# A change to a kernel

A Trainium2 kernel in raw Bass. Each change is traced through the code before it is run; then its result is given, and at the end why.

## The inputs

From the reference program:

~~~python
D_MODEL = 1024
BATCH = 1
SEQ = 256
DEPTH = 2
N_MIXERS = 4
N_MEM = 256
EPS = 1e-6
NEG = -1e30
D_FF = ((8 * D_MODEL // 3 + 255) // 256) * 256
POOL_WINDOWS = (2, 4, 8, 16)
POOL_GROUP = D_MODEL // len(POOL_WINDOWS)
NSA_HEADS = 16
NSA_KV_HEADS = 4
NSA_HEAD_DIM = D_MODEL // NSA_HEADS
NSA_CMP_BLOCK = 32
NSA_CMP_STRIDE = 16
NSA_SEL_BLOCK = 64
NSA_N_SELECT = 16
NSA_WINDOW = 512
NSA_CMP_HIDDEN = 4 * NSA_HEAD_DIM
NSA_Q_BLOCK = 64
NSA_KV_WIDTH = NSA_KV_HEADS * NSA_HEAD_DIM
NSA_FORCE = 1e4
NSA_IN_WIDTH = D_MODEL + 6 * NSA_KV_WIDTH + 3 * NSA_HEADS
GLA_HEADS = 4
GLA_DK = D_MODEL // 2 // GLA_HEADS
GLA_DV = D_MODEL // GLA_HEADS
GLA_GATE_RANK = 16
GLA_TAU = 16.0
GLA_CHUNK = 64
GLA_IN_WIDTH = 2 * GLA_HEADS * GLA_DK + 2 * GLA_HEADS * GLA_DV + GLA_GATE_RANK
CONV_WIDTH = 31
XATTN_HEADS = 4
XATTN_HEAD_DIM = D_MODEL // XATTN_HEADS
F32 = jnp.float32
DEPTH_2 = 1
HEAD_DIM = 64
DIFF_HEADS = 4
DIFF_V_DIM = 2 * HEAD_DIM
DSA_HEADS = 4
DSA_LATENT = 128
def setup_inputs(seed=0):
    out = dict(first_inputs(seed))
    for name, value in second_inputs(seed + 1).items():
        if name != "x":
            out[name + "_2"] = value
    return out
def setup_inputs(seed=0):
    import zlib
    import numpy as np
    out = dict(_drawn_inputs(seed))
    spreads = {}
    factors = {'ffn1_norm': 3.989,
     'mix_norm': 3.039,
     'xattn_norm': 8.0,
     'mem_norm': 8.0,
     'ffn2_norm': 5.268,
     'pool_b': 2.711,
     'norm_mix_2': 4.531,
     'gate_b_2': 8.0,
     'diff_lambda_2': 6.101,
     'diff_subln_2': 8.0,
     'dsa_kv_norm_2': 8.0,
     'norm_mlp_2': 3.582}
    for name, (base, spread) in spreads.items():
        noise = np.random.default_rng([zlib.crc32(name.encode()), seed]).standard_normal(out[name].shape)
        drawn = base * np.exp(spread * noise) if base else spread * noise
        out[name] = __import__('jax').numpy.asarray(drawn.astype(out[name].dtype))
    for name, factor in factors.items():
        out[name] = (out[name] * factor).astype(out[name].dtype)
    return out
~~~

## The kernel

This version passes the check below. Parts that the changes do not touch are left out, as marked.

~~~python
import math
from contextlib import ExitStack
import numpy as np
import concourse.bass as bass
from concourse import mybir
F32 = mybir.dt.float32
F32R = mybir.dt.float32r
ALU = mybir.AluOpType
ACT = mybir.ActivationFunctionType
AX = mybir.AxisListType.X
P = 128
D = 1024
S = 256
T = S // P
# ... lines 15 to 23 left out
N_CMP, CMP_BLOCK, CMP_STRIDE, CMP_HID = 15, 32, 16, 256
COLS = dict(aq=0, ak=512, av=1024, bq=1536, bkv=2048, biq=2176, bik=2432, biw=2464,
            cq=2472, ck=2728, cv=2984, g=3240)
N_BUCKETS, MAX_DISTANCE = 32, 128
TOPK = 64
LAM_INIT = 0.8 - 0.6 * math.exp(-0.3 * 0)
POOL_WINDOWS = (2, 4, 8, 16)
C_IDENT, C_FLIP, C_CAUSAL, C_CMP, C_VIS = 0, 128, 256, 512, 544
C_HOT, C_BAND, C_END = 546, 930, 930 + 4 * 384
def constant_table():
    c = np.zeros((P, C_END), np.float32)
    i = np.arange(P)
    c[i, C_IDENT + i] = 1.0
    c[i, C_FLIP + 127 - i] = 1.0
    q, k = i[:, None], i[None, :]
    c[:, C_CAUSAL + 128:C_CAUSAL + 256] = np.where(k <= q, 0.0, NEG)
    n = np.arange(N_CMP)
    for t in range(T):
        end = n * CMP_STRIDE + CMP_BLOCK - 1
        c[:, C_CMP + 16 * t:C_CMP + 16 * t + N_CMP] = np.where(end[None, :] <= 128 * t + q, 0.0, NEG)
    c[:, C_VIS] = i >= CMP_BLOCK - 1
    dist = 255 - np.arange(384)
    half = N_BUCKETS // 2
    nf = np.maximum(dist, 1).astype(np.float32)
    large = half + (np.log(nf / np.float32(half)) / np.float32(math.log(MAX_DISTANCE / half))
                    * np.float32(N_BUCKETS - half)).astype(np.int32)
    bucket = np.where(dist < half, dist, np.minimum(large, N_BUCKETS - 1))
    bucket = np.where(dist < 0, N_BUCKETS, bucket)
    c[bucket, C_HOT + np.arange(384)] = 1.0
    for w, win in enumerate(POOL_WINDOWS):
        for tile, to in ((0, np.arange(S)), (1, np.arange(P, S))):
            frm = tile * P + i
            gap = to[None, :] - frm[:, None]
            cnt = np.minimum(to + 1, win).astype(np.float32)
            m = np.where((gap >= 0) & (gap < win), np.float32(1) / cnt[None, :], 0) - (gap == 0)
            at = C_BAND + 384 * w + 256 * tile
            c[:, at:at + len(to)] = m
    return c
class Uses:
    def __init__(self):
        self.n = [0] * SLOTS
    def next(self, slot):
        self.n[slot] += 1
        return self.n[slot]
class Count:
    def __init__(self):
        self.n = 0
    def next(self, k=1):
        self.n += k
        return self.n
def build(nc, A, out, upto=None):
    ds = bass.ds
    with ExitStack() as ctx:
        def sb(name, shape, dt=F32):
            return ctx.enter_context(nc.sbuf_tensor(name, shape, dt))
        def sem(name):
            return ctx.enter_context(nc.semaphore(name))
        raw = sb("raw", [P, SLOTS, SLAB])
        whi = sb("whi", [P, SLOTS, SLAB], F32R)
        wlo = sb("wlo", [P, SLOTS, SLAB], F32R)
        x = sb("x", [P, T, D])
        xn = sb("xn", [P, T, D])
        aT_hi = sb("aT_hi", [P, KD, S], F32R)
        aT_lo = sb("aT_lo", [P, KD, S], F32R)
        hs = sb("hs", [P, T, 512])
        hT_hi = sb("hT_hi", [P, 4, S], F32R)
        hT_lo = sb("hT_lo", [P, 4, S], F32R)
        gain = sb("gain", [P, 2, D])
        cst = sb("cst", [P, C_HOT])
        area = sb("area", [P, 14000])
        zero = sb("zero", [P, 512], F32R)
        small = sb("small", [P, 64])
        ps = ctx.enter_context(nc.psum_tensor("ps", [P, 8, 512], F32))
        ident = cst[:, C_IDENT:C_IDENT + 128]
        ssq, var, rstd = small[:, 0:2], small[:, 2:4], small[:, 4:6]
        minus_half = small[:, 6:8]
        nmx, den, rec = small[:, 8:14], small[:, 14:20], small[:, 20:26]
        landed = [sem(f"landed{s}") for s in range(SLOTS)]
        hi_ready = [sem(f"hi_ready{s}") for s in range(SLOTS)]
        lo_ready = [sem(f"lo_ready{s}") for s in range(SLOTS)]
# ... lines 104 to 110 stand in the diff
        pool_step, act_step, dve_step = sem("pool_step"), sem("act_step"), sem("dve_step")
        act_evac, dve_evac = sem("act_evac"), sem("dve_evac")
        gate_half, silu_made, hid_made = sem("gate_half"), sem("silu_made"), sem("hid_made")
        hid_turned, hT_hi_made, hT_made = sem("hid_turned"), sem("hT_hi_made"), sem("hT_made")
        scored, maxed, exped, weighed = sem("scored"), sem("maxed"), sem("exped"), sem("weighed")
        probs_turned, probs_kept, pv_done = sem("probs_turned"), sem("probs_kept"), sem("pv_done")
        o_hi, o_kept = sem("o_hi"), sem("o_kept")
        cmp_scored, cmp_centred, cmp_exped, cmp_weighed = (sem(f"cmp_{n}") for n in ("scored", "centred", "exped", "weighed"))
        cmp_turned, cmp_kept = sem("cmp_turned"), sem("cmp_kept")
        cmp_hid_turned, cmp_hid_kept = sem("cmp_hid_turned"), sem("cmp_hid_kept")
        pos_in, w2_in, gelu_made, cmp_made = (sem(n) for n in ("pos_in", "w2_in", "gelu_made", "cmp_made"))
        cond_in, cond_made = sem("cond_in"), sem("cond_made")
        ada_landed, ada_used, ada_out = ([sem(f"{n}{b}") for b in range(2)] for n in ("ada_landed", "ada_used", "ada_out"))
        ada_in, ada_summed, ones_made = sem("ada_in"), sem("ada_summed"), sem("ones_made")
        hot_in, dist_made, dist_out, skew_in = (sem(n) for n in ("hot_in", "dist_made", "dist_out", "skew_in"))
        lam_summed, row_in, gate_b_in, bias_turned = (sem(n) for n in ("lam_summed", "row_in", "gate_b_in", "bias_turned"))
        summed, powered, index_scored, lat_kept = (sem(n) for n in ("summed", "powered", "index_scored", "lat_kept"))
        branch_done, branch_kept, mask_row = sem("branch_done"), sem("branch_kept"), sem("mask_row")
        stored, relu_made, index_read = sem("stored"), sem("relu_made"), sem("index_read")
        kT = area[:, 0:2048].rearrange("p (k s) -> p k s", k=KD)
        vm = area[:, 2048:4096].rearrange("p (t d) -> p t d", t=T)
        qT = area[:, 4096:6144].rearrange("p (k s) -> p k s", k=KD)
        PT = area[:, 6144:8192]
        pool_b = area[:, 6144:7168]
        pool_s = area[:, 7168:8192]
        band = area[:, 8192:8192 + 4 * 384].rearrange("p (w c) -> p w c", w=4)
        xnf = xn[:, :, :].rearrange("p t n -> p (t n)")
        hsf = hs[:, :, :].rearrange("p t n -> p (t n)")
        Pb = [xnf[:, 512 * b:512 * b + 512] for b in range(3)]
        ksT = area[:, 6144:7168].rearrange("p (g s) -> p g s", g=4)
        kwT = area[:, 7168:8192].rearrange("p (g s) -> p g s", g=4)
        vs = area[:, 8192:8704].rearrange("p (t n) -> p t n", t=T)
        vw = area[:, 8704:9216].rearrange("p (t n) -> p t n", t=T)
        gates = area[:, 9216:9312].rearrange("p (t n) -> p t n", t=T)
        blk = area[:, 9344:11264].rearrange("p (v j g n) -> p v j g n", v=2, j=16, g=4)
        nsaP = [area[:, 9344 + 2048 * b:11392 + 2048 * b].rearrange("p (r n) -> p r n", r=4) for b in range(2)]
        nsaPc = [a.rearrange("p (r n) -> p r n", r=4) for a in (area[:, 13440:13952], hsf[:, 512:1024])]
        cmpP = hsf[:, 0:512].rearrange("p (t h n) -> p t h n", t=T, h=NSA_H)[:, :, :, 0:N_CMP]
        cmp_max, cmp_rec = (xnf[:, c:c + 32].rearrange("p (t h) -> p t h", t=T) for c in (1888, 1920))
        pos_rows, posT = hsf[0:32, 0:128], hsf[:, 128:160]
        hidT = hsf[:, 160:400].rearrange("p (v h n) -> p v h n", v=2, h=2)
        cmp_pieces = ((0, 900 + P), (900 + P, 1920 - 900 - P))
        hid_rows = [xnf[0:4 * N_CMP, 256 * v:256 * v + 256] for v in range(2)]
        w2k = hsf[:, 400:656].rearrange("p (h n) -> p h n", h=2)
        w2v = hsf[:, 656:784].rearrange("p (h n) -> p h n", h=2)
        kcT = xnf[:, 1568:1628]
        vcmp = xnf[0:15, 1628:1884]
        aTf_hi = aT_hi[:, :, :].rearrange("p k s -> p (k s)")
        aTf_lo = aT_lo[:, :, :].rearrange("p k s -> p (k s)")
        yT = area[:, 0:2048].rearrange("p (k s) -> p k s", k=KD)
        yTf = area[:, 0:2048]
        mod = area[:, 0:3072]
        out_gate = area[:, 2048:3072]
        bgate = area[:, 3072:9216].rearrange("p (t n) -> p t n", t=T)
        aqT = area[:, 9216:10240].rearrange("p (k s) -> p k s", k=4)
        akT = area[:, 10240:11264].rearrange("p (k s) -> p k s", k=4)
        av = area[:, 11264:12288].rearrange("p (t n) -> p t n", t=T)
        bqT = area[:, 9216:10240].rearrange("p (k s) -> p k s", k=4)
        kvn = area[:, 10240:10496].rearrange("p (t n) -> p t n", t=T)
        iqT = area[:, 10496:11008].rearrange("p (k s) -> p k s", k=2)
        ikT = area[:, 11008:11264]
        cqT = area[:, 11264:11776].rearrange("p (k s) -> p k s", k=2)
        ckT = area[:, 11776:12288].rearrange("p (k s) -> p k s", k=2)
        cv = area[:, 12288:12800].rearrange("p (t n) -> p t n", t=T)
        iw = area[:, 12800:12816].rearrange("p (t n) -> p t n", t=T)
        bias = area[:, 12816:13840].rearrange("p (h k) -> p h k", h=4)
        kvT = area[:, 1536:1792]
        w_uv = area[:, 1792:2048].rearrange("p (h e) -> p h e", h=4)
        oA = hsf.rearrange("p (t h e) -> p t h e", t=T, h=4)
        PTd = hsf.rearrange("p (h m q) -> p h m q", h=4, m=2)
        skew = gain[:, 1, :].rearrange("p (h k) -> p h k", h=4)
        PTu = [xnf[:, 1056 + 256 * b:1312 + 256 * b] for b in range(2)]
        o_lat, score_part = xnf[:, 1056:1568], xnf[:, 1568:1824]
        sel = [yT[:, 4:5 + t, P * t:P * t + P] for t in range(T)]
        index_bank = (2, 3, 6, 7)
        work = [xnf[:, 1056:1184], xnf[:, 1184:1440]]
        top8 = [xnf[:, 1824:1832], xnf[:, 1960:1968]]
        subln, kv_gain = xnf[:, 1568:1696], xnf[:, 1832:1960]
        condT = area[:, 13952:13960]
        ada_turns = [(range(0, 2), 1), (range(2, 10), 1), (range(10, 12), 0)]
# ... lines 191 to 213 left out
        def program(e):
            for l in L:
                e.norm(5 * l, mem=True)
# ... lines 217 to 264 left out
        def _(sp):
            uses = Uses()
            stages = Count()
            def slab(slot, halves, n=None):
                if n is None:
                    n = uses.next(slot)
                if not (type(n) is int and n == 1):
                    sp.wait_ge(lo_ready[slot], n - 1)
                for dst, src in halves:
                    sp.dma_start(dst, src).then_inc(landed[slot], 16)
# ... lines 275 to 285 left out
            def ada_slabs(turn):
                w = A["ada_w_2"][0].rearrange("(k p) n -> p k n", p=P)
                for c in ada_turns[turn][0]:
                    for s in range(2):
                        if c == ada_turns[turn][0][0]:
                            sp.wait_ge(lo_ready[2 + s], uses.n[2 + s])
                        else:
                            sp.wait_ge(ada_used[s], c)
                        d = raw[:, 2 + s, :].rearrange("p (k n) -> p k n", k=4)
                        for j in range(2):
                            sp.dma_start(d[:, 2 * j:2 * j + 2, :], w[:, 4 * s + 2 * j:4 * s + 2 * j + 2, 512 * c:512 * c + 512])\
# ... lines 297 to 300 left out
            class Sp:
                def norm(self, m, mem=False, turn=True, keep=False, modulate=False):
                    stages.next()
                def kv(self, l):
                    stages.next()
                    for c in range(4):
                        chunk(A["xattn_w_kv"][l], 512 * c, 512, 2 * (c % 2))
                        if l == 0 and c < T:
                            sp.dma_start(x[:, c, :], A["x"][0, c * P:(c + 1) * P, :]).then_inc(x_in, 16)
                def ffn(self, w_in, w_out):
# ... lines 311 to 325 left out
                    with sp.Fori(1, rounds) as i:
# ... lines 327 to 345 left out
                def project(self, w, gated=False):
                    stages.next()
                    if not gated:
                        for s in range(2):
                            sp.wait_ge(ada_used[s], ada_seen[s])
# ... lines 351 to 355 left out
                    for c in range(2):
                        chunk(w, 512 * c, 512, 2 * c)
                    for c, c0 in enumerate((1024, 1280, 1536, 2048)):
                        chunk(w, c0, 256, 2 * (c % 2))
                    wv = w.rearrange("(k p) n -> p k n", p=P)
                    for s in range(2):
                        d = raw[:, s, :].rearrange("p (k h n) -> p k h n", k=4, h=2)
                        slab(s, [(d[:, :, h, :], wv[:, 4 * s:4 * s + 4, c0:c0 + 256]) for h, c0 in enumerate((1792, 2304))])
                    chunk(w, 2560, 48, 2)
                def nsa_compress(self):
                    stages.next()
                    for v in range(2):
                        w = A["nsa_cmp_w1"][0, v].rearrange("(j p) n -> p j n", p=P)
                        for s in range(2):
                            d = raw[:, 2 * v + s, :].rearrange("p (j n) -> p j n", j=8)
                            slab(2 * v + s, [(d[:, 4 * j:4 * j + 4, :], w[:, 8 * s + 4 * j:8 * s + 4 * j + 4, :])
                                             for j in range(2)])
                def nsa_attend(self):
                    stages.next()
                    chunk(A["nsa_w_o"][0], 0, 512, 0)
                    ada_slabs(1)
                def skip(self, *_):
                    stages.next()
                ada = diff_bias = diff = latent = dsa = skip
                def moba(self):
                    stages.next(2)
                def wide_inputs(self):
                    stages.next()
                    w = A["w_in_2"][0]
                    chunk(w, COLS["g"], 512, 0)
                    pieces(w, [(0, COLS["biq"], 256)] + [(256 + 32 * j, COLS["bik"], 32) for j in range(4)]
                           + [(384, COLS["biw"], 8)], 392, 2)
                    for c in range(1, 6):
                        chunk(w, COLS["g"] + 512 * c, 512, 2 * ((c + 1) % 2))
                    for c, n in enumerate(("aq", "ak", "av"), 7):
                        chunk(w, COLS[n], 512, 2 * (c % 2))
                def sparse_inputs(self):
                    stages.next(2)
                    w = A["w_in_2"][0]
                    chunk(w, COLS["bq"], 512, 0)
                    pieces(w, [(0, COLS["bkv"], P), (P, COLS["cv"], 256)], 384, 2)
                    chunk(w, COLS["cq"], 512, 0)
                def merge(self):
                    stages.next()
                    a = A["w_br_a_2"][0].rearrange("(k p) n -> p k n", p=P)
                    for s in range(2):
                        d = raw[:, s, :].rearrange("p (k n) -> p k n", k=4)
                        slab(s, [(d[:, 2 * j:2 * j + 2, :], a[:, 2 * j:2 * j + 2, 512 * s:512 * s + 512]) for j in range(2)])
                    for s, n in ((2, "w_br_b_2"), (3, "w_br_c_2")):
                        w = A[n][0].rearrange("(k p) n -> p k n", p=P)
                        d = raw[:, s, :].rearrange("p (k n) -> p k n", k=2)
                        slab(s, [(d[:, j:j + 1, :], w[:, j:j + 1, :]) for j in range(2)])
                def mlp(self):
                    stages.next()
                    rounds = 8
                    wi = A["w_ff1_2"][0].rearrange("(k p) n -> p k n", p=P)
                    wo = A["w_ff2_2"][0].rearrange("(k p) n -> p k n", p=P)
                    base = list(uses.n)
                    def up(i):
                        for s in range(2):
                            d = raw[:, s, :].rearrange("p (k n) -> p k n", k=4)
                            slab(s, [(d[:, 2 * j:2 * j + 2, :], wi[:, 4 * s + 2 * j:4 * s + 2 * j + 2, ds(512 * i, 512)])
                                     for j in range(2)], base[s] + i + 1)
                    def down(i, first=2):
                        for s in range(2):
                            d = raw[:, first + s, :].rearrange("p (k n) -> p k n", k=2)
                            slab(first + s, [(d[:, j:j + 1, :], wo[:, ds(4 * i + 2 * s + j, 1), :]) for j in range(2)],
                                 base[2 + s] + i + 1 if first == 2 else None)
                    up(0)
                    with sp.Fori(1, rounds) as i:
                        up(i)
                        down(i - 1)
                    for s in range(4):
                        uses.n[s] += rounds - s // 2
                    down(rounds - 1, 0)
                def end(self):
                    sp.wait_ge(stage_act, stages.n)
                    sp.wait_ge(stage_dve, stages.n)
                def cut(self):
                    if upto != "mix_0":
# ... lines 436 to 441 stand in the diff
                sp.dma_start(out[0, t * P:(t + 1) * P, :], x[:, t, :]).then_inc(stored, 16)
            sp.wait_ge(stored, 16 * T)
        @block.gpsimd
        def _(pool):
            stages, steps = Count(), Count()
            squares = Count()
            def enter():
                if stages.n:
                    pool.wait_ge(stage_act, stages.n)
                    pool.wait_ge(stage_dve, stages.n)
                stages.next()
            def load_gain(m):
                pool.dma_start(gain[:, m % 2, :], gains[m].unsqueeze(0).to_broadcast([P, D])).then_inc(gain_in[m % 2], 16)
            def power(src, dst, n, mean):
                pool.tensor_scalar(var8[:, 0:n], src, 1.0 / mean, EPS, ALU.mult, ALU.add).then_inc(pool_step, 1)
                pool.wait_ge(pool_step, steps.next())
                return pool.tensor_tensor(dst, var8[:, 0:n], minus_half8[:, 0:n], ALU.pow)
            def spread(to, row, done):
                pool.dma_start(to, row.unsqueeze(0).to_broadcast([P, row.shape[0]])).then_inc(done, 16)
            def load_skew(b):
                pool.dma_start(skew, bass.AP(dist_dram.tensor, 4 * 384 * b, [[1, P], [384, 4], [1, S]])).then_inc(skew_in, 16)
            def store_ada(turn):
                cs, buf = ada_turns[turn]
                for c in cs:
                    pool.wait_ge(ada_used[1], c + 1)
                    pool.dma_start(ada_dram[c], ada_acc(c, buf)).then_inc(ada_out[c % 2], 16)
                for b in range(2):
# ... lines 469 to 475 stand in the diff
                    for t in range(T):
                        pool.wait_ge(squared, squares.next())
                        power(ssq[:, t:t + 1], rstd[:, t:t + 1], 1, D).then_inc(rstd_made, 1)
                        pool.wait_ge(rstd_made, 2 * m + t + 1)
                    if m + 1 < len(gains):
                        load_gain(m + 1)
                    self.norms = m + 1
                    if m == 9:
                        self.load_ada(0)
                        pool.dma_start(hot, A["constants"][0:33, C_HOT:C_HOT + 384]).then_inc(hot_in, 16)
                        pool.dma_start(rel[0:32], A["rel_bias_2"]).then_inc(hot_in, 16)
                        pool.memset(rel[32:33], NEG).then_inc(mask_row, 1)
                        pool.wait_ge(mask_row, 1)
                        spread(lam_in, A["diff_lambda_2"][0].rearrange("a d -> (a d)"), hot_in)
                def kv(self, l):
                    enter()
                    if l == 0:
                        pool.dma_start(condT, A["c_2"].rearrange("a (k p) -> p (a k)", p=P), allow_slow_non_contiguous=True)\
                            .then_inc(cond_in, 16)
                def ffn(self, w_in, w_out):
                    enter()
                    if self.norms == 2:
                        pool.dma_start(pool_b, A["pool_b"][0].unsqueeze(0).to_broadcast([P, D])).then_inc(mix_in, 16)
                        pool.dma_start(pool_s, A["pool_scale"][0].unsqueeze(0).to_broadcast([P, D])).then_inc(mix_in, 16)
                        pool.dma_start(area[:, 8192:8192 + 4 * 384], A["constants"][:, C_BAND:C_END]).then_inc(mix_in, 16)
                    if self.norms == 5:
                        load_mem()
                def pool(self):
                    enter()
                def query(self, l):
                    enter()
                def cross(self, l):
                    enter()
                    store_ada(2 * l)
                def project(self, w, gated=False):
                    enter()
                    if gated:
                        self.load_ada(1)
                def load_ada(self, part):
                    pool.dma_start(ada_parts, ada_dram[6 * part:6 * part + 6].rearrange("c p n -> p c n")).then_inc(ada_in, 16)
                    spread(ada_bias, A["ada_b_2"][0][3072 * part:3072 * part + 3072], ada_in)
                def nsa_inputs(self):
                    enter()
                    pool.dma_start(pos_rows, A["nsa_cmp_pos"][0].rearrange("v (j a) d -> (v j) (a d)", a=2))\
                        .then_inc(pos_in, 16)
                    for to, v in ((w2k[:, :, 0:64], 0), (w2k[:, :, 64:128], 0), (w2v, 1)):
                        pool.dma_start(to, A["nsa_cmp_w2"][0, v].rearrange("(h p) n -> p h n", p=P)).then_inc(w2_in, 16)
                def nsa_compress(self):
                    enter()
                def nsa_attend(self):
                    enter()
                    store_ada(1)
                def ada(self, part):
                    enter()
                    pool.memset(ones, 1.0).then_inc(ones_made, 1)
                    pool.wait_ge(ones_made, part + 1)
                    if part == 0:
                        pool.wait_ge(dist_made, 2)
                        pool.dma_start(dist_dram, dist_rows).then_inc(dist_out, 16)
                def wide_inputs(self):
                    enter()
                    for t in range(T):
                        spread(bgate[:, t, :], A["gate_b_2"][0], gate_b_in)
                    pool.wait_ge(dist_out, 16)
                    load_skew(0)
                    spread(subln, A["diff_subln_2"][0], row_in)
                def diff_bias(self):
                    enter()
                def diff(self):
                    enter()
                    load_skew(1)
                def sparse_inputs(self):
                    enter()
                    pool.wait_ge(summed, 1)
                    power(ss8, rstd8, 8, P).then_inc(powered, 1)
                    spread(kv_gain, A["dsa_kv_norm_2"][0], row_in)
                    pool.dma_start(w_uv, A["dsa_w_uv_2"][0].rearrange("h r e -> r h e")).then_inc(row_in, 16)
                    enter()
                def latent(self):
                    enter()
                    load_skew(2)
                    pool.wait_ge(summed, 3)
                    power(ss8[:, 0:2], rstd8[:, 0:2], 2, P).then_inc(powered, 1)
                def dsa(self, t):
                    enter()
                def moba(self):
                    enter()
                    enter()
                def merge(self):
                    enter()
                def mlp(self):
                    enter()
                def end(self):
# ... lines 569 to 575 stand in the diff
            pool.memset(minus_half, -0.5).then_inc(pool_step, 1)
            pool.memset(zero.bitcast(F32)[:, :], 0.0).then_inc(zero_made, 1)
            pool.wait_ge(pool_step, steps.next())
            program(Pool())
        @block.scalar
        def _(act):
            stages, steps, uses, done = Count(), Count(), Uses(), Uses()
            c_sq, c_turned, c_ffn = Count(), Count(), Count()
            units, groups = Count(), Count()
            def enter(updates_x=False):
                if stages.n:
                    act.wait_ge(stage_dve, stages.n)
                    act.wait_ge(stage_act, stages.n)
                stages.next()
                fresh[0] = updates_x
                x_updates.next(int(updates_x))
            fresh, x_updates = [False], Count()
            def leave():
                act.drain().then_inc(stage_act, 1)
            arrived = [0] * SLOTS
            def split(slot, n=None, doubled=False, transfers=2):
                if n is None:
                    n = uses.next(slot)
                if type(n) is int:
                    arrived[slot] += 16 * transfers
                    act.wait_ge(landed[slot], arrived[slot])
                else:
                    act.wait_ge(landed[slot], 32 * n + (arrived[slot] - 32 * uses.n[slot]))
                if not (type(n) is int and n == 1):
                    act.wait_ge(consumed[slot], n - 1)
                to, of = twice(slot) if doubled else (whi[:, slot, :], raw[:, slot, :])
                act.activation(to, of, ACT.Copy).then_inc(hi_ready[slot], 1)
            def chunks(count, evac, doubled=(), transfers=(), after=None):
                for c in range(count):
                    if c + 1 == count and count % 2 == 0:
                        next_slabs()
                    if c + 1 < count:
                        for s in range(2):
                            split(2 * ((c + 1) % 2) + s, doubled=c + 1 in doubled,
                                  transfers=dict(transfers).get(c + 1, 2))
                    pair = 2 * (c % 2)
                    done.next(pair)
                    act.wait_ge(consumed[pair + 1], done.next(pair + 1))
                    evac(c, 4 * (chunk_no.n % 2)).then_inc(act_evac, 1)
                    chunk_no.next()
                    if after:
                        after(c)
            chunk_no = Count()
            def next_slabs():
                for s in range(2):
                    split(s)
            def turned(banks):
                for b in range(banks):
                    act.wait_ge(rows_turned, c_turned.next())
                    t, k = b // 2, 4 * (b % 2)
                    act.activation(aT_hi[:, k:k + 4, t * P:(t + 1) * P],
                                   ps[:, b, :].rearrange("p (k n) -> p k n", k=4), ACT.Copy).then_inc(aT_hi_made, 1)
            class Act:
                def norm(self, m, mem=False, turn=True, keep=False, modulate=False):
                    early = fresh[0]
                    if early:
                        act.wait_ge(x_half, x_updates.n)
                        act.wait_ge(stage_act, stages.n)
                        stages.next()
# ... lines 640 to 651 stand in the diff
                            act.wait_ge(squared, c_sq.n)
                        junk = hs[:, :, :].rearrange("p t n -> p (t n)") if mem else xn[:, t, :]
                        act.activation(junk, src[:, t, :], ACT.Square, accum_out=ssq[:, t:t + 1])\
                           .then_inc(squared, 1)
                        c_sq.next()
                    if m == 0:
                        next_slabs()
                    if turn:
                        turned(4)
                    leave()
                def kv(self, l):
                    enter()
                    def evac(c, b):
                        if c < 2:
                            return act.activation(kT[:, 4 * c:4 * c + 2, :], ps[:, b, :], ACT.Copy)
                        return act.activation(vm[:, 0, 512 * (c - 2):512 * (c - 1)], ps[:, b, :], ACT.Copy)
                    chunks(4, evac)
                    leave()
                def ffn(self, w_in, w_out):
                    enter(updates_x=True)
                    rounds = FF // HI
                    ub, db, fb = list(uses.n), list(done.n), c_ffn.n
                    def first_half(i):
                        act.wait_ge(gate_half, fb + i + 1)
                        act.activation(hs[:, 0, 0:HI], ps[:, 4, 0:HI], ACT.Silu).then_inc(silu_made, 1)
                        act.wait_ge(consumed[1], db[1] + i + 1)
                        act.activation(hs[:, 1, 0:HI], ps[:, 5, 0:HI], ACT.Silu).then_inc(silu_made, 1)
                    def second_half(i):
                        act.wait_ge(hid_turned, fb + i + 1)
                        act.activation(hT_hi[:, 0:2, :], ps[:, 6, :], ACT.Copy).then_inc(hT_hi_made, 1)
                    with act.Fori(0, rounds - 1) as i:
                        split(0, ub[0] + i + 1)
                        first_half(i)
                        split(1, ub[1] + i + 1)
                        second_half(i)
                        split(2, ub[2] + i + 1)
                    for s in range(3):
                        uses.n[s] += rounds - 1
                        arrived[s] += 32 * (rounds - 1)
                    split(3)
                    first_half(rounds - 1)
                    second_half(rounds - 1)
                    for s in range(4):
                        done.n[s] += (rounds, rounds, rounds - 1, 1)[s]
                    next_slabs()
                    c_ffn.next(rounds)
                    leave()
                def pool(self):
                    enter(updates_x=True)
                    act.wait_ge(cond_in, 16)
                    act.activation(condT, condT, ACT.Silu).then_inc(cond_made, 1)
                    split(2)
                    for b in range(4):
                        act.wait_ge(rows_turned, c_turned.next())
                        act.activation(aT_hi[:, 2 * b:2 * b + 2, :], ps[:, b, :], ACT.Copy).then_inc(aT_hi_made, 1)
                    done.next(2)
                    leave()
                def query(self, l):
                    enter()
                    chunks(2, lambda c, b: act.activation(qT[:, 4 * c:4 * c + 2, :], ps[:, b, :], ACT.Copy,
                                                          scale=1.0 / 16))
                    leave()
                def cross(self, l):
                    enter()
                    def exps(u):
                        U = units.n + u
                        act.wait_ge(maxed, U + 1)
                        if u >= 3:
                            act.wait_ge(probs_turned, U - 2)
                        act.activation(Pb[u % 3][:, 0:S], ps[:, u % 3, 0:S], ACT.Exp, bias=nmx[:, 2 * (u % 3):2 * (u % 3) + 1],
                                       accum_out=den[:, 2 * (u % 3):2 * (u % 3) + 1]).then_inc(exped, 1)
                    def keep(u):
                        h, t = u // 2, u % 2
                        act.wait_ge(probs_turned, units.n + u + 1)
                        if h >= 2:
                            act.wait_ge(pv_done, groups.n + h - 1)
                        act.activation(PTc(h)[:, :, t * P:(t + 1) * P],
                                       ps[:, 3 + u % 2, 0:S].rearrange("p (m q) -> p m q", m=2),
                                       ACT.Copy).then_inc(probs_kept, 1)
                    def out_hi(h):
# ... lines 732 to 1009 left out
        def _(dve):
# ... lines 1011 to 1079 left out
            class Dve:
                def norm(self, m, mem=False, turn=True, keep=False, modulate=False):
                    enter()
                    dve.wait_ge(gain_in[m % 2], 16 * (m // 2 + 1))
                    src = xn if mem else x
                    to = x if keep else xn
# ... lines 1086 to 1088 left out
                    for t in range(T):
# ... lines 1090 to 1092 left out
                        if modulate:
                            step(last)
                            last = dve.tensor_tensor(xn[:, t, :], xn[:, t, :], mod[:, 0:1024], ALU.add)
# ... lines 1096 to 1149 left out
                def pool(self):
# ... lines 1151 to 1160 left out
                    for b in range(4):
                        t, c = b // 2, slice(512 * (b % 2), 512 * (b % 2) + 512)
                        step(dve.tensor_tensor(xn[:, t, c], ps[:, 4 + b, :], pool_s[:, c], ALU.mult))
                        last = dve.tensor_tensor(x[:, t, c], x[:, t, c], xn[:, t, c], ALU.add)
# ... lines 1165 to 1520 left out
                def merge(self):
# ... lines 1522 to 1529 left out
                    for br in range(3):
                        dve.wait_ge(branch_done, 4 + br)
                        for t in range(T):
                            g = bgate[:, t, 1024 * br:1024 * br + 1024].rearrange("p (c n) -> p c n", c=2)
                            y = ps[:, 4 * (br % 2) + 2 * t:4 * (br % 2) + 2 * t + 2, :]
                            m = xn[:, t, :].rearrange("p (c n) -> p c n", c=2)
# ... lines 1536 to 1540 left out
                        if br:
                            dve.wait_ge(branch_kept, 3 + br + 1)
                            for t in range(T):
                                g = bgate[:, t, 1024 * br:1024 * br + 1024]
                                last = dve.tensor_tensor(xn[:, t, :], xn[:, t, :], g, ALU.add)
# ... lines 1546 to 1549 left out
                def mlp(self):
# ... lines 1551 to 1569 left out
                    for t in range(T):
                        y = xn[:, t, :]
# ... lines 1572 to 1591 left out
        def _(pe):
# ... lines 1593 to 1632 left out
            def turn_rows(normed=None):
                for b in range(4):
# ... lines 1635 to 1637 left out
                    for k in range(4):
                        f = 4 * (b % 2) + k
                        last = pe.transpose(ps[:, b, P * k:P * k + P], xn[:, t, P * f:P * f + P], ident)
                    last.then_inc(rows_turned, 1)
            class Pe:
                def norm(self, m, mem=False, turn=True, keep=False, modulate=False):
# ... lines 1644 to 1701 left out
                def pool(self):
                    enter()
                    pe.wait_ge(mix_in, 48)
                    for b in range(4):
                        for j in range(2):
                            k = 2 * b + j
                            o = ps[:, b, S * j:S * j + S]
                            pe.matmul(o, xn[:, 0, P * k:P * k + P], band[:, k // 2, 0:S], start=True, stop=False)
                            last = pe.matmul(o[:, P:S], xn[:, 1, P * k:P * k + P], band[:, k // 2, S:S + P],
# ... lines 1711 to 2106 left out
            pe.wait_ge(const_in, 16)
            pe.wait_ge(zero_made, 1)
            program(Pe())
_NAMES = ["x", "mem", "ffn1_norm", "ffn1_w_in", "ffn1_w_out", "mix_norm", "xattn_norm", "mem_norm", "xattn_w_q",
# ... lines 2111 to 2121 left out
    A = {n: nc.dram_tensor(f"in_{n}", a.shape, F32, kind="ExternalInput").ap() for n, a in arrays.items()}
# ... lines 2123 to 2126 left out
~~~

## The check

Each version is built for the chip and then run in the instruction-level simulator with its race detector on. The run must end, and the outputs must be finite and agree with the reference within bounds. A version can fail by a data race, a semaphore race, a deadlock, NaN or inf, wrong values, a read of memory that it has not written, or a refusal by the build. The simulator fills memory that was never written with NaN and refuses most reads of bytes that still belong to an earlier tile.

## Change 1, to the kernel above

~~~diff
--- before.py
+++ after.py
@@ -104,7 +104,7 @@
         consumed = [sem(f"consumed{s}") for s in range(SLOTS)]
         stage_act, stage_dve = sem("stage_act"), sem("stage_dve")
         x_half = sem("x_half")
-        x_in, mem_in, const_in, gain_in = sem("x_in"), sem("mem_in"), sem("const_in"), [sem(f"gain_in{b}") for b in range(2)]
+        x_in, mem_in, const_in, gain_in = sem("x_in"), [sem(f"mem_in{l}") for l in range(2)], sem("const_in"), [sem(f"gain_in{b}") for b in range(2)]
         zero_made, mix_in = sem("zero_made"), sem("mix_in")
         squared, rstd_made, rows_normed = sem("squared"), sem("rstd_made"), sem("rows_normed")
         rows_turned, aT_hi_made, aT_made = sem("rows_turned"), sem("aT_hi_made"), sem("aT_made")
@@ -436,6 +436,8 @@
                         chunk(A["xattn_w_q"][0], 0, 512, 0)
                     sp.wait_ge(stage_act, stages.n)
                     sp.wait_ge(stage_dve, stages.n)
+            for t in range(T):
+                sp.dma_start(xn[:, t, :], A["mem"][0, t * P:(t + 1) * P, :]).then_inc(mem_in[0], 16)
             sp.dma_start(cst[:, :], A["constants"][:, 0:C_HOT]).then_inc(const_in, 16)
             program(Sp())
             for t in range(T):
@@ -469,7 +471,7 @@
                     pool.wait_ge(ada_out[b], 16 * (cs[-1] + 1) // 2)
             def load_mem():
                 for t in range(T):
-                    pool.dma_start(xn[:, t, :], A["mem"][0, t * P:(t + 1) * P, :]).then_inc(mem_in, 16)
+                    pool.dma_start(xn[:, t, :], A["mem"][0, t * P:(t + 1) * P, :]).then_inc(mem_in[1], 16)
             class Pool:
                 def norm(self, m, mem=False, turn=True, keep=False, modulate=False):
                     enter()
@@ -569,7 +571,6 @@
                     pass
                 def cut(self):
                     pass
-            load_mem()
             load_gain(0)
             pool.memset(minus_half8, -0.5).then_inc(pool_step, 1)
             pool.wait_ge(pool_step, steps.next())
@@ -640,12 +641,12 @@
                         fresh[0] = False
                     else:
                         enter()
-                    if mem:
-                        act.wait_ge(mem_in, 32 * (m // 5 + 1))
                     if m == 1:
                         act.wait_ge(x_in, 16 * T)
                     src = xn if mem else x
                     for t in range(T):
+                        if mem:
+                            act.wait_ge(mem_in[m // 5], 16 * T)
                         if early and t:
                             act.wait_ge(stage_dve, stages.n - 1)
                         if mem and t:
~~~

### Trace

1. The diff, in order.
- `mem_in` turns from one semaphore into a list of two.
- The SP block issues T = 2 DMAs of `A["mem"]` into `xn[:, t, :]`, incrementing `mem_in[0]`, ahead of the `cst` load.
- `load_mem` on Pool increments `mem_in[1]`.
- The start-up `load_mem()` on Pool is removed.
- ScalarE's `norm` drops `act.wait_ge(mem_in, 32 * (m // 5 + 1))` and gains `act.wait_ge(mem_in[m // 5], 16 * T)` inside the `t` loop.

2. The list, indices and counts. `program` calls `e.norm(5 * l, mem=True)`, so for layers 0 and 1 m is 0 and 5, and `m // 5` is 0 and 1, both inside the list. `mem_in[0]` gets 2 × 16 = 32 from SP. `mem_in[1]` gets 2 × 16 = 32 from the call under `if self.norms == 5`. Each wait asks for 16 × 2 = 32. Previously the second wait was for 64 on a single counter. One semaphore is added; the printed declarations amount to roughly a hundred, against 256 in the Trainium skill's overview.

3. Can a wait be met by the wrong increments? The Trainium skill's DMA page warns that with two DMAs in flight on one semaphore, an intermediate value does not say which bytes have landed. Two transfers do share `mem_in[0]`, and a wait for 16 at t = 0 would fall into this. The code waits for 32 at both trips, the sum of everything that ever increments that semaphore, so both rows of `xn` have landed. The same holds for `mem_in[1]`. At t = 1 the wait is already satisfied and does nothing.

4. The SP loads. The new lines stand at the level of `sp.dma_start(cst[:, :], ...)`, after class `Sp`, and are issued once. Destination `xn[:, t, :]` is [128, 1024] fp32 and the source has 128 rows of 1024; no cast is involved, so a plain DMA from SP is legal. Nothing precedes them on SP, and they wait on nothing, so they cannot block. Could an earlier engine have touched `xn`? Pool's start-up lines write `gain`, `minus_half8`, `minus_half` and `zero`. The first printed ScalarE use is the Square, behind the wait.

5. Other readers of `xn` in norm 0. ScalarE reads `src[:, t, :]` after 32 and then increments `squared`. Pool waits on `squared` and increments `rstd_made`. The lines in DVE's norm before its use of `xn` (1086 to 1088, 1090 to 1092) are left out, so its wait for `rstd_made` cannot be quoted. The printed chain supplies the fact it needs: a value derived from `squared` stands after both loads. Whether a hidden line names `mem_in` is not shown; no printed line other than those edited does.

6. Does removing Pool's start-up load take away an order? Pool now begins with `load_gain(0)`, whose `gain_in[0]` count is unchanged at 16. `pool_step` counts are untouched, as the removed DMAs never incremented it. The removed block held no waits.

7. The second load. Pool enters the ffn at `self.norms == 5` after `pool.wait_ge(stage_act, ...)` and the `stage_dve` one, then writes `xn`. Could it overlap SP's first load? ScalarE passed `mem_in[0]` ≥ 32 before leaving norm 0, and its `act.drain().then_inc(stage_act, 1)` comes later, so the Pool writes follow the SP writes. `xn` hazards against intermediate readers are governed by the unchanged `enter`.

8. The moved wait, m = 5. `early` is taken from `fresh[0]`, as the preceding ffn sets it with `enter(updates_x=True)`. The order is `x_half`, `stage_act`, then `mem_in[1]` ≥ 32 at t = 0, then the Square. Only `if m == 1` and the assignment of `src` lie between the old and new position, and neither reads `xn`. At t = 1 the `stage_dve` and `squared` waits follow as before. Is there a cycle? Pool issued the load in the ffn stage, before its own norm entry, so ScalarE waits for something that needs nothing from norm 5. For m = 0 SP issues at once. No cycle appears.

9. Weighing. Layout, values and counts are the same as before; the data comes from the same rows through another queue. The riskiest new access is SP's unguarded write of `xn` at the start, closed by `act.wait_ge(mem_in[m // 5], 16 * T)` at the full total of 32. The remaining doubt is the unprinted lines. The forecast is that the version passes.

Verdict before the run: it passes the check (chance of passing: 93 in 100).

### Result

The version passed the check.

## Why change 1 passed

A near version failed with a semaphore race:

~~~text
SemaphoreRace: Activation (I-1070) waits for semaphore $120 mem_in0 >= 16, which can be met by SP (I-52) (incremented it to 16) and also by SP (I-53) (incremented it to 32): on hardware the wait may pass after either.
~~~

From that version to this one:

~~~diff
--- before.py
+++ after.py
@@ -647,5 +647,5 @@
                     for t in range(T):
                         if mem:
-                            act.wait_ge(mem_in[m // 5], 16 * (t + 1) if m == 0 else 16 * T)
+                            act.wait_ge(mem_in[m // 5], 16 * T)
                         if early and t:
                             act.wait_ge(stage_dve, stages.n - 1)
~~~

The riskiest place is ScalarE's wait ahead of the Square that reads `xn[:, t, :]`. SP issues two loads in a row, both with `.then_inc(mem_in[0], 16)` and no wait between them, so `mem_in[0]` goes from 0 to 32 with both transfers in flight.

This version waits with `act.wait_ge(mem_in[m // 5], 16 * T)`. With T = 2 that is 32, which needs both increments, so it cannot pass until both halves of `xn` have landed. The t = 1 wait repeats the same threshold.

The near version used `16 * (t + 1) if m == 0 else 16 * T`, which is 16 at m = 0, t = 0. The message names this wait: `mem_in0 >= 16` "can be met by SP (I-52)" or "also by SP (I-53)". Reaching 16 does not show which load arrived. Only the threshold differs between the two versions, so it decides the result.

The rule is in the message, and the Trainium skill's DMA page agrees: a transfer's completions come separately from up to 16 engines, so a later DMA's early completions can fill the count for an earlier one. No chip run is shown.

The trace in hindsight. The forecast was right. Step 3 decided it: it names the wait for 16 at t = 0 as the trap, which is the near version's fault, and closes it with the total of 32. Recounting gives 2 × 16 = 32 and the old second threshold 32 × 2 = 64, as stated. Step 9's "counts are the same as before" is loose: by step 2 the second wait's threshold fell from 64 to 32. Step 5 rested on left-out DVE lines and said so; step 8's claim that the preceding ffn sets `fresh[0]` rests on the left-out body of `program`. For the simulator, the pass settles the doubt over DVE's ordering and over a hidden use of the old `mem_in` name.

To carry over. When a change moves DMA loads or their wait, add up all increments that can be in flight on that semaphore: a threshold below the total does not tell which transfer landed, even when one queue issued them in order, unless the increments it leaves out are ordered after the wait or after the ones it counts.
